# A change to a kernel

A Trainium2 kernel in Tile. Each change is traced through the code before it is run; then its result is given, and at the end why.

## The inputs

From the reference program:

~~~python
D_MODEL = 1024
BATCH = 1
SEQ = 512
DEPTH = 1
ATTN_GROUPS = ((128, 1), (512, 4), (2048, 16))
N_ATTN_GROUPS = len(ATTN_GROUPS)
HEADS_PER_GROUP = 6
ATTN_HEADS = N_ATTN_GROUPS * HEADS_PER_GROUP
HEAD_DIM = 64
ATTN_WIDTH = ATTN_HEADS * HEAD_DIM
ATTN_OUT_WIDTH = HEADS_PER_GROUP * HEAD_DIM
REL_BUCKETS = 32
REL_MAX_DISTANCE = 2048
POOL_WINDOWS = (2, 4, 8, 16)
POOL_WIDTH = D_MODEL
POOL_GROUP = POOL_WIDTH // len(POOL_WINDOWS)
SSD_INNER = D_MODEL
SSD_HEAD_DIM = 64
SSD_HEADS = SSD_INNER // SSD_HEAD_DIM
SSD_GROUPS = 2
SSD_STATE = 128
SSD_CONV = 4
SSD_CHUNK = 128
SSD_XBC = SSD_INNER + 2 * SSD_GROUPS * SSD_STATE
D_FF = 2816
FFN_CONV = 3
N_BRANCH = 3
NORM_EPS = 1e-6
IN_SPLIT_SIZES = (ATTN_WIDTH, ATTN_WIDTH, ATTN_WIDTH, POOL_WIDTH, SSD_INNER, SSD_XBC, SSD_HEADS, N_BRANCH * D_MODEL)
IN_WIDTH = sum(IN_SPLIT_SIZES)
kernel_name = "hybrid_gated_dilattn_pool_ssd_trunk"
~~~

The reference program's inputs, by name, type and shape:

~~~text
x: float32 [1, 512, 1024]
rel_bias: float32 [32, 18]
ln1_g: float32 [1, 1024]
w_in: float32 [1, 1024, 10128]
b_gate: float32 [1, 3072]
w_a: float32 [1, 384, 1024]
pool_w: float32 [1, 4, 256, 256]
pool_scale: float32 [1, 1024]
w_b: float32 [1, 1024, 1024]
ssd_conv_w: float32 [1, 4, 1536]
ssd_conv_b: float32 [1, 1536]
ssd_dt_bias: float32 [1, 16]
ssd_a_log: float32 [1, 16]
ssd_d: float32 [1, 16]
ssd_norm_w: float32 [1, 1024]
w_c: float32 [1, 1024, 1024]
w_o: float32 [1, 1024, 1024]
ln2_g: float32 [1, 1024]
ffn_w_up: float32 [1, 1024, 5632]
ffn_conv_w: float32 [1, 3, 5632]
ffn_conv_b: float32 [1, 5632]
ffn_w_down: float32 [1, 2816, 1024]
final_g: float32 [1024]
~~~

## The kernel

This version passes the check below. Parts that the changes do not touch are left out, as marked.

~~~python
import math
from contextlib import ExitStack
import numpy as np
import concourse.bass as bass
import concourse.tile as tile
from concourse import mybir
from concourse._compat import with_exitstack
F32 = mybir.dt.float32
F32R = mybir.dt.float32r
AF = mybir.ActivationFunctionType
OP = mybir.AluOpType
AX = mybir.AxisListType
P = 128
S = 512
D = 1024
KD = D // P
EPS = 1e-6
HEADS = 6
DH = 64
AW = 1152
GROUPS = ((128, 1), (512, 4), (2048, 16))
BUCKETS = 32
MAXDIST = 2048
NEG = -1e30
SH = 16
DFF = 2816
KF = DFF // P
C_Q, C_K, C_V = 0, AW, 2 * AW
C_POOL = 3 * AW
C_Z = C_POOL + D
C_XBC = C_Z + D
C_DT = C_XBC + 1536
C_GATE = C_DT + SH
R_OFF = (0, 384, 640)
R_LEN = (384, 256, 256)
R_ALL = 896
STEPS = (1, 1, 4)
def _bucket(dist):
    half = BUCKETS // 2
    if dist < half:
        return dist
    large = half + int(math.log(dist / half) / math.log(MAXDIST / half) * (BUCKETS - half))
    return min(large, BUCKETS - 1)
def _constants():
    eye = np.eye(P, dtype=np.float32)
    tri = np.triu(np.ones((P, P), np.float32))
    hot = np.zeros((BUCKETS + 1, R_ALL), np.float32)
    for (window, dil), off, n, zero, step in zip(GROUPS, R_OFF, R_LEN, (255, 127, 127), STEPS):
        for j in range(n):
            rel = (zero - j) // step
            if (zero - j) % step == 0 and 0 <= rel <= window // dil:
                hot[_bucket(rel * dil), off + j] = 1.0
            else:
                hot[BUCKETS, off + j] = NEG
    ramp = np.ones((4, 16), np.float32)
    for g in range(4):
        w = 2 << g
        for t in range(w):
            ramp[g, t] = w / (t + 1.0)
    return {"c_eye": eye, "c_tri": tri, "c_hot": hot, "c_ramp": ramp}
class Job:
    def __init__(self, parts, k, c, body):
        self.parts, self.k, self.c, self.body = parts, k, c, body
        self.raw = self.split = None
        self.late = self.short = False
@with_exitstack
def trunk(ctx: ExitStack, tc, out, x, rel_bias, ln1_g, w_in, b_gate, w_a, pool_w, pool_scale, w_b,
          ssd_conv_w, ssd_conv_b, ssd_dt_bias, ssd_a_log, ssd_d, ssd_norm_w, w_c, w_o, ln2_g,
          ffn_w_up, ffn_conv_w, ffn_conv_b, ffn_w_down, final_g, c_eye, c_tri, c_hot, c_ramp):
    nc = tc.nc
    act, dve, pool, pe, sp = nc.scalar, nc.vector, nc.gpsimd, nc.tensor, nc.sync
    x, w_in, w_a, w_b, w_c, w_o = x[0], w_in[0], w_a[0], w_b[0], w_c[0], w_o[0]
    w_up, w_down = ffn_w_up[0], ffn_w_down[0]
    out = out[0]
    cpool = ctx.enter_context(tc.tile_pool(name="const", bufs=1))
    rows = ctx.enter_context(tc.tile_pool(name="rows", bufs=1))
    wraw = ctx.enter_context(tc.tile_pool(name="wraw", bufs=2))
    wspl = ctx.enter_context(tc.tile_pool(name="wspl", bufs=2))
    upool = ctx.enter_context(tc.tile_pool(name="upool", bufs=1))
    big = ctx.enter_context(tc.tile_pool(name="big", bufs=NBIG))
    alp = ctx.enter_context(tc.tile_pool(name="alp", bufs=6))
    tiny = ctx.enter_context(tc.tile_pool(name="tiny", bufs=8))
    psum = ctx.enter_context(tc.tile_pool(name="psum", bufs=4, space=bass.MemoryType.PSUM))
    dram = ctx.enter_context(tc.tile_pool(name="dram", bufs=1, space=bass.MemoryType.DRAM))
    if ORDERED:
        ctx.enter_context(tc.manual_schedule(engines=ORDERED))
    def T(name, dt=F32, shape=(P, S)):
        return big.tile(list(shape), dt, name=name, tag="t")
    def A(name):
        return alp.tile([P, S], F32, name=name, tag="al")
    def MM(name):
        return psum.tile([P, S], F32, name=name, tag="mm")
    def SM(name):
        return psum.tile([P, S], F32, name=name, tag="sm")
    def small(name, shape, dt=F32):
        return tiny.tile(list(shape), dt, name=name, tag="tiny")
    eye = cpool.tile([P, P], F32, name="eye")
    tri = cpool.tile([P, P], F32, name="tri")
    ones = cpool.tile([P, P], F32, name="ones")
    waiting, running = [], []
    second = []
    def flush():
        while second:
            second.pop(0)()
    def step():
        flush()
        for it in list(running):
            try:
                next(it)
            except StopIteration:
                running.remove(it)
        if waiting:
            it = waiting.pop(0)
            running.append(it)
            try:
                next(it)
            except StopIteration:
                running.remove(it)
    def after(n, it):
        for _ in range(n):
            yield
        yield from it
    def finish():
        while waiting or running:
            step()
    def fetch(job, cuts=1):
        raw = job.raw = wraw.tile([P, job.k, job.c], F32, name="raw", tag="raw")
        at = 0
        for src in job.parts:
            n = src.shape[-1] // cuts
            for i in range(cuts):
                sp.dma_start(raw[:, :, at:at + n], src[:, :, i * n:(i + 1) * n])
                at += n
    def split(job, cuts=1, later=False, eng=None, halves=False):
        k, c = job.k, job.c
        h = wspl.tile([P, k, c], F32R, name="wh", tag="wh")
        l = wspl.tile([P, k, c], F32R, name="wl", tag="wl")
        w = c // cuts
        job.split = h, l
        def high(i):
            o = slice(i * w, (i + 1) * w)
            act.copy(h[:, :, o], job.raw[:, :, o])
        def low(i):
            o = slice(i * w, (i + 1) * w)
            (eng or dve).tensor_tensor(l[:, :, o], job.raw[:, :, o], h[:, :, o].bitcast(F32),
                                       OP.subtract)
        def lows():
            for i in range(cuts):
                low(i)
                yield
# ... lines 151 to 159 left out
        for _ in lows():
            pass
    def wsrc(w, k0, k1, c0, c1):
        return w[k0 * P:k1 * P, c0:c1].rearrange("(k p) c -> p k c", p=P)
    def mm3(ps, wh, wl, xh, xl, ks, first=True, last=True, flip=False):
        n, total = 0, 3 * len(ks)
        for a, b in ((wh, xh), (wh, xl), (wl, xh)):
            for k in ks:
                l, r = (b(k), a(k)) if flip else (a(k), b(k))
                pe.matmul(ps, l, r, start=first and n == 0, stop=last and n == total - 1)
                n += 1
    def chunk_a(ps, ws, j, xh, xl, ks, lo=0, hi=S, k0=0):
        wh, wl = ws
        mm3(ps[:, lo:hi], lambda k: wh[:, k0 + k, j * P:(j + 1) * P],
            lambda k: wl[:, k0 + k, j * P:(j + 1) * P],
            lambda k: xh(k)[:, lo:hi], lambda k: xl(k)[:, lo:hi], ks)
    def jobs_a(w, c0, count, xh, xl, nk, evac, width=256):
        per = width // P
        for i in range(0, count, per):
            def body(ws, i=i):
                for j in range(per):
                    ps = MM("pa")
                    chunk_a(ps, ws, j, xh, xl, range(nk))
                    evac(i + j, ps)
                    if nk > 4 or j % 2:
                        step()
            yield Job([wsrc(w, 0, nk, c0 + i * P, c0 + i * P + width)], nk, width, body)
    def jobs_b(parts_of, c, xh, xl, nk, evac, kstep=4, mk=None, blocks=range(4), tail=0,
               turn_over=False):
        acc = {}
        starts = list(range(0, nk, kstep))
        held = []
        def use(k0, k1, ws, tb):
            wh, wl = ws
            mm3(acc[tb][:, :c], lambda k: wh[:, k - k0, :], lambda k: wl[:, k - k0, :],
                lambda k: xh(k, tb), lambda k: xl(k, tb), range(k0, k1),
                k0 == 0, k1 == nk, flip=True)
        for n, k0 in enumerate(starts):
            k1 = min(nk, k0 + kstep)
            def body(ws, n=n, k0=k0, k1=k1):
                if n == 0:
                    for tb in blocks:
                        acc[tb] = (mk or MM)("pb")
                late = n >= len(starts) - tail
                if late:
                    held.append((k0, k1, ws))
                if late and n < len(starts) - 1:
                    return
                for tb in blocks:
                    for a in (held if late else [(k0, k1, ws)]):
                        use(*a, tb)
                    if k1 == nk:
                        evac(tb, acc[tb])
                    if tb % 2:
                        step()
            job = Job(parts_of(k0, k1), k1 - k0, c, body)
            job.short = len(blocks) < 4
            if turn_over and n == len(starts) - 1:
                job.late = True
                def body(ws, job=job, inner=body):
                    late_split.append(job.prepare(later=True))
                    inner(ws)
                job.body = body
            yield job
    def rstd_of(ss, cols, n):
        sq, v, r, t, r2 = (small(nme, [P, cols]) for nme in ("sq", "v", "r", "rt", "r2"))
        dve.tensor_scalar(v, ss, 1.0 / n, EPS, OP.mult, OP.add)
        act.activation(sq, v, AF.Sqrt)
        dve.reciprocal(r, sq)
        if cols == 1:
            dve.scalar_tensor_tensor(t, r, v, r, OP.mult, OP.mult)
        else:
            dve.tensor_mul(t, r, r)
            dve.tensor_mul(t, t, v)
        dve.tensor_scalar(t, t, -0.5, 1.5, OP.mult, OP.add)
        dve.tensor_mul(r2, t, r)
        return r2
    def squares(eng, src, ss):
        junk = T("junk")
        if eng is act:
            act.activation(junk, src, AF.Square, accum_out=ss)
        else:
            dve.scalar_tensor_tensor(junk, src, 1.0, src, OP.mult, OP.mult, accum_out=ss)
    def grow(src):
        g = rows.tile([P, D], F32, name="grow", tag="grow")
        sp.dma_start(g, src.partition_broadcast(P))
        return g
    def norm_turn(us, uh, ul, tb):
        for h in range(2):
            ps = SM("uT")
            for j in range(4):
                pe.transpose(ps[:, j * P:(j + 1) * P], us[h][:, j * P:(j + 1) * P], eye)
            pv = ps.rearrange("p (j t) -> p j t", j=4)
            hh = uh[:, 4 * h:4 * h + 4, tb * P:(tb + 1) * P]
            act.copy(hh, pv)
            dve.tensor_sub(ul[:, 4 * h:4 * h + 4, tb * P:(tb + 1) * P], pv, hh.bitcast(F32))
    def norm_early(t, g):
        ss, v0, xg = small("ss", [P, 1]), cpool.tile([P, 1], F32, name=f"v0_{len(V0)}"), T("xg")
        squares(act, t, ss)
        dve.tensor_scalar(v0, ss, 1.0 / D, EPS, OP.mult, OP.add)
        pool.tensor_tensor(xg, t, g[:, :S], OP.mult)
        V0.append(v0)
        return v0, xg
    def norm_late(t, g, v0, outs):
        ss, v, sq, r, rt = (small(n, [P, 1]) for n in ("ss", "v", "sq", "r", "rt"))
# ... lines 265 to 273 left out
        for o, src in outs(xg):
            dve.tensor_scalar(o, src, r, rt, OP.mult, OP.mult)
    V0 = []
    uh = upool.tile([P, KD, S], F32R, name="uh", tag="uh")
    ul = upool.tile([P, KD, S], F32R, name="ul", tag="ul")
    def uhk(k):
        return uh[:, k, :]
    def ulk(k):
        return ul[:, k, :]
    def columns(specs, name):
        total = sum(n for _, n in specs)
        r = T(name + "r")
        c = cpool.tile([P, total], F32, name=name)
        at, offs = 0, []
        for src, n in specs:
            sp.dma_start(r[at:at + n, :P], src)
            offs.append(at)
            at += n
        def turn():
            ps = SM(name + "p")
            pe.transpose(ps[:, :total], r[:total, :P], eye[:total, :total])
            dve.tensor_copy(c, ps[:, :total])
        return c, offs, turn
    bias = []
    def bias_rows():
# ... lines 299 to 302 left out
        sp.dma_start(hot[1][:BUCKETS + 1, :R_ALL - S], c_hot[:, S:])
        def part(tiles, lo, n):
            i = lo // S
            return tiles[i][:, lo - i * S:lo - i * S + n]
        def rows():
            rv = [T(f"rv{i}") for i in range(2)]
            rd = dram.tile([HEADS, R_ALL], F32, name="rdram")
# ... lines 310 to 332 left out
    def bias_of(g, h):
        if g == 0:
            return bias[h // 2][:, (h % 2) * 256:(h % 2) * 256 + 256]
        o = 256 * (g - 1) + (h % 2) * P
        return bias[3 + h // 2][:, o:o + P]
    def perm(ap, g):
        return ap if g == 0 else ap.rearrange("p (j r) -> p r j", r=4)
    def grouped(ap, g):
        return ap.rearrange("p (r j) -> p r j", r=4)[:, :, ::-1]
    def blocked(ap, g):
        return ap.rearrange("p (r j) -> p r j", r=4) if g == 0 else perm(ap, g)
    def plain(ap, g):
        return ap if g == 0 else ap.rearrange("p (r j) -> p r j", r=4)
    dtr = cpool.tile([P, 4, SH], F32, name="dtr")
    V, QK, OT, NM, LS = {}, {}, {}, {}, {}
    def v_jobs(g):
        extra = SH if g == 0 else 0
        def parts(k0, k1):
            c = C_V + 384 * g
            r = [wsrc(w_in, k0, k1, c, c + 384)]
            if extra:
                r.append(wsrc(w_in, k0, k1, C_DT, C_DT + SH))
            return r
        def evac(tb, ps):
            t = T(f"v{g}")
            (act.copy if tb % 2 else dve.tensor_copy)(t[:, :384], ps[:, :384])
            if extra:
                dve.tensor_copy(dtr[:, tb, :], ps[:, 384:400])
            if g == 0:
                V[g, tb] = t
                return
            if tb == 0:
                for n in range(4):
                    V[g, n] = T(f"vr{g}")
            for n in range(4):
                sp.dma_start(V[g, n][32 * tb:32 * tb + 32, :384], t[n:P:4, :384])
# ... lines 369 to 372 left out
            def body(ws, i=i):
                for j, which in enumerate("qk"):
                    ps = MM("pqk")
                    chunk_a(ps, ws, j, uhk, ulk, range(KD))
                    t = T(f"{which}{g}")
                    if which == "q":
                        act.mul(grouped(t, g), blocked(ps, g), 0.125)
                    else:
                        dve.tensor_copy(plain(t, g), perm(ps, g))
                    QK[which, g, i] = t
                    step()
            cq, ck = C_Q + 384 * g + i * P, C_K + 384 * g + i * P
            yield Job([wsrc(w_in, 0, KD, cq, cq + P), wsrc(w_in, 0, KD, ck, ck + P)], KD, 256, body)
    def attend(g):
        nm = cpool.tile([P, 4, HEADS], F32, name=f"nm{g}")
        ls = cpool.tile([P, 4, HEADS], F32, name=f"ls{g}")
# ... lines 389 to 453 left out
        def stats():
            for src, store, nme in ((nm, NM, "nmT"), (ls, LS, "lsT")):
                ps = SM("pst")
                for n in range(4):
                    pe.transpose(ps[:HEADS, n * P:(n + 1) * P], src[:, n, :], eye)
                t = T(nme)
                dve.tensor_copy(blocked(t[:HEADS], g), grouped(ps[:HEADS], g))
                store[g] = t
            return
            yield
        for c in range(3):
            for nb, bank in enumerate(banks):
                for hh in range(2):
                    waiting.append(item(2 * c + hh, nb, bank))
        waiting.append(after(2, stats()))
    AO = []
    def combine():
# ... lines 471 to 486 left out
        wd = dram.tile([3, HEADS, S], F32, name="wd")
# ... lines 488 to 501 left out
    def split_o(c):
        for g in (1, 2):
            dve.tensor_tensor(OT[0, c], OT[0, c], OT[g, c], OP.add)
        ah, al = T("ah", F32R), T("al", F32R)
        act.copy(ah, OT[0, c])
        AO.append((ah, al))
        yield
        dve.tensor_sub(al, OT[0, c], ah.bitcast(F32))
    ramp = cpool.tile([P, 4, 16], F32, name="ramp")
    DP, YB = {}, {}
    def pool_evac(m, ps):
        g = m // 2
        w = 2 << g
        u = T("pu")
        act.copy(u, ps)
        cur, sh = u, 1
        while sh < w:
            nxt = T("psw")
            pool.tensor_tensor(nxt[:, sh:], cur[:, sh:], cur[:, :S - sh], OP.add)
            pool.tensor_copy(nxt[:, :sh], cur[:, :sh])
            cur, sh = nxt, sh * 2
        pool.tensor_tensor(cur[:, :w], cur[:, :w], ramp[:, g, :w], OP.mult)
        def later():
            yield
            d = T("pd")
            dve.scalar_tensor_tensor(d, cur, 1.0 / w, u, OP.mult, OP.subtract)
            dh, dl = T("pdh", F32R), T("pdl", F32R)
            act.copy(dh, d)
            dve.tensor_sub(dl, d, dh.bitcast(F32))
            DP[m] = (dh, dl)
        running.append(later())
    def pool_out_job():
        def body(ws):
            for m in range(8):
                g, j = m // 2, m % 2
                ps = MM("ppw")
                chunk_a(ps, ws, j, lambda k: DP[2 * g + k][0], lambda k: DP[2 * g + k][1], range(2),
                        k0=2 * g)
                yh, yl = T("ybh", F32R), T("ybl", F32R)
                sc = col[:, o_ps + m:o_ps + m + 1]
                act.mul(yh, ps, sc)
                dve.scalar_tensor_tensor(yl, ps, sc, yh.bitcast(F32), OP.mult, OP.subtract)
                YB[m] = (yh, yl)
                if m % 4 == 3:
                    step()
        yield Job([pool_w[0].rearrange("g (k p) d -> p (g k) d", p=P)], 8, 256, body)
    XS, YT, Y = {}, {}, {}
    def xbc_evac(m, ps):
        t = T("xcv")
        act.activation(t, ps, AF.Identity, bias=col[:, o_cb + m:o_cb + m + 1],
                       scale=col[:, o_cw + 36 + m:o_cw + 36 + m + 1])
        for k in range(3):
            sh = 3 - k
            dve.scalar_tensor_tensor(t[:, sh:], ps[:, :S - sh],
                                     col[:, o_cw + 12 * k + m:o_cw + 12 * k + m + 1],
                                     t[:, sh:], OP.mult, OP.add)
        XS[m] = t
    n16 = 4 * SH
    cst = {}
    def ssd_prep():
        f = lambda nme: cst.setdefault(nme, cpool.tile([P, n16], F32, name=nme))
        b16 = cst["b16"] = cpool.tile([P, 3, SH], F32, name="b16")
        for i, src in enumerate((ssd_dt_bias, ssd_a_log, ssd_d)):
            sp.dma_start(b16[:, i, :], src[0].partition_broadcast(P))
        yield
        v4 = lambda t: t.rearrange("p (a b) -> p a b", a=4)
        bc = lambda i: b16[:, i, :].unsqueeze(1).to_broadcast([P, 4, SH])
        xx, t, u, s, zz, dtv, a = (f(nme) for nme in ("dtx", "dtt", "dtu", "dts", "dtz", "dtv", "dta"))
        dve.tensor_tensor(v4(xx), dtr, bc(0), OP.add)
        dve.scalar_tensor_tensor(t, xx, -1.0, xx, OP.mult, OP.max)
        act.activation(t, t, AF.Exp, scale=-1.0)
        act.activation(b16[:, 1, :], b16[:, 1, :], AF.Exp)
        yield
        dve.tensor_scalar(u, t, 2.0, None, OP.add)
        dve.reciprocal(u, u)
        dve.tensor_mul(s, t, u)
        dve.tensor_mul(zz, s, s)
        dve.tensor_scalar(u, zz, 2.0 / 17, 2.0 / 15, OP.mult, OP.add)
        for d in (13, 11, 9, 7, 5, 3, 1):
            dve.tensor_mul(u, u, zz)
            dve.tensor_scalar(u, u, 2.0 / d, None, OP.add)
        dve.tensor_mul(u, u, s)
        dve.scalar_tensor_tensor(dtv, xx, 0.0, u, OP.max, OP.add)
        dve.scalar_tensor_tensor(v4(a), v4(dtv), -1.0, bc(1), OP.mult, OP.mult)
        yield
        yield
        ps = SM("pcs")
        pe.matmul(ps[:, :n16], tri, a, start=True, stop=True)
        pe.matmul(ps[:, n16:2 * n16], ones, a, start=True, stop=True)
        acs, tot, dec, ea = (f(nme) for nme in ("acs", "tot", "dec", "ea"))
        dve.tensor_copy(acs, ps[:, :n16])
        dve.tensor_copy(tot, ps[:, n16:2 * n16])
        dve.tensor_tensor(dec, tot, acs, OP.subtract)
        act.activation(dec, dec, AF.Exp)
        act.activation(tot, tot, AF.Exp)
        act.activation(ea, acs, AF.Exp)
        yield
        pt = SM("pact")
        for c in range(4):
            pe.transpose(pt[:SH, c * P:(c + 1) * P], acs[:, c * SH:(c + 1) * SH], eye)
        at = T("acst")
        dve.tensor_copy(at[:SH], pt[:SH])
        ad = cst["ad"] = dram.tile([SH, S], F32, name="ad")
        sp.dma_start(ad, at[:SH])
    def hb(t, c, h0, n=8):
        return t[:, c * SH + h0:c * SH + h0 + n].unsqueeze(2).to_broadcast([P, n, DH])
    def h3(t):
        return t.rearrange("p (h d) -> p h d", h=8)
    btok, prev, done = {}, {}, set()
    def btok_item(gi):
        ps = SM("pbt")
        for c in range(4):
            pe.transpose(ps[:, c * P:(c + 1) * P], XS[8 + gi][:, c * P:(c + 1) * P], eye)
        t = btok[gi] = T("btok")
        act.copy(t, ps)
        return
        yield
    def ssd_item(c, gi):
        cs = slice(c * P, (c + 1) * P)
        dtv, acs, dec, tot, ea, b16, ad = (cst[n] for n in ("dtv", "acs", "dec", "tot", "ea", "b16", "ad"))
        als = []
        for q in range(2):
            al = A("al")
            h0 = 8 * gi + 4 * q
            sp.dma_start(al.rearrange("p (h l) -> p h l", h=4), ad[h0:h0 + 4, cs].partition_broadcast(P))
            als.append(al)
        ps = SM("pxs")
        for j in range(4):
            pe.transpose(ps[:, j * P:(j + 1) * P], XS[4 * gi + j][:, cs], eye)
        xc, y = T("xc"), T("y")
        dve.tensor_tensor(h3(xc), h3(ps), hb(dtv, c, 8 * gi), OP.mult)
        dve.tensor_tensor(h3(y), h3(ps), b16[:, 2, 8 * gi:8 * gi + 8].unsqueeze(2)
                          .to_broadcast([P, 8, DH]), OP.mult)
        Y[c, gi] = y
        pcb = SM("pcb")
        pe.matmul(pcb[:, :P], XS[8 + gi][:, cs], XS[10 + gi][:, cs], start=True, stop=True)
        cbt = T("cbt", F32, (P, P))
        dve.tensor_tensor(cbt, pcb[:, :P], tri, OP.mult)
        if c < 3:
            xd = T("xd")
            pool.tensor_tensor(h3(xd), h3(xc), hb(dec, c, 8 * gi), OP.mult)
        yield
        for q in range(2):
            a3 = als[q].rearrange("p (h l) -> p h l", h=4)
            for j in range(4):
                i = c * SH + 8 * gi + 4 * q + j
                dve.tensor_scalar(a3[:, j, :], a3[:, j, :], acs[:, i:i + 1], 0.0, OP.subtract, OP.min)
            act.activation(als[q], als[q], AF.Exp)
        yield
        for q in range(2):
            a3 = als[q].rearrange("p (h l) -> p h l", h=4)
            dve.tensor_tensor(a3, a3, cbt.unsqueeze(1).to_broadcast([P, 4, P]), OP.mult)
        yield
        if c and c < 3:
            nw = T("st")
            pool.tensor_tensor(h3(nw), h3(prev[gi]), hb(tot, c, 8 * gi), OP.mult)
        yield
        py = SM("py")
        for q in range(2):
            for j in range(4):
                o = (4 * q + j) * DH
                pe.matmul(py[:, o:o + DH], als[q][:, j * P:(j + 1) * P], xc[:, o:o + DH],
                          start=True, stop=True)
        if c:
            po = SM("pyo")
            pe.matmul(po, XS[10 + gi][:, cs], prev[gi], start=True, stop=True)
            t = T("yo")
            dve.tensor_tensor(h3(t), h3(po), hb(ea, c, 8 * gi), OP.mult)
        dve.tensor_tensor(y, y, py, OP.add)
        if c:
            pool.tensor_tensor(y, y, t, OP.add)
        done.add((c, gi))
        if c < 3:
            pst = SM("pst")
            pe.matmul(pst, btok[gi][:, cs], xd, start=True, stop=True)
            if c == 0:
                nw = T("st")
                act.copy(nw, pst)
            else:
                dve.tensor_tensor(nw, nw, pst, OP.add)
            prev[gi] = nw
    def ssd_start():
        for m in (8, 9, 0, 1, 2, 3, 10, 4, 5, 6, 7, 11):
            act.activation(XS[m], XS[m], AF.Silu)
        for gi in range(2):
            waiting.append(btok_item(gi))
        for c, gi, gap in SSD_ORDER:
            waiting.append(ssd_item(c, gi))
            for _ in range(gap):
                waiting.append(iter(()))
        for c in range(3):
            waiting.append(split_o(c))
    ssg = cpool.tile([P, 8], F32, name="ssg")
    def z_jobs(gi):
        def evac(tb, ps):
            t = T("zs")
            act.activation(t, ps, AF.Silu)
            assert (tb, gi) in done
            y = Y[tb, gi]
            dve.tensor_tensor(y, y, t, OP.mult)
            squares(act, y, ssg[:, 4 * gi + tb:4 * gi + tb + 1])
        return jobs_b(lambda k0, k1: [wsrc(w_in, k0, k1, C_Z + S * gi, C_Z + S * gi + S)], S,
                      lambda k, tb: uh[:, k, tb * P:(tb + 1) * P],
                      lambda k, tb: ul[:, k, tb * P:(tb + 1) * P], KD, evac)
    def y_norm(gi):
        g = cst["norm_w"]
        r = rstd_of(ssg[:, 4 * gi:4 * gi + 4], 4, S)
        for tb in range(4):
            y = Y[tb, gi]
            dve.scalar_tensor_tensor(y, y, r[:, tb:tb + 1], g[:, gi * S:(gi + 1) * S],
                                     OP.mult, OP.mult)
        yield
        yield
        for j in range(4):
            ps = SM("pyt")
            for tb in range(4):
                pe.transpose(ps[:, tb * P:(tb + 1) * P], Y[tb, gi][:, j * P:(j + 1) * P], eye)
            yh, yl = T("yth", F32R), T("ytl", F32R)
            act.copy(yh, ps)
            dve.tensor_sub(yl, ps, yh.bitcast(F32))
            YT[4 * gi + j] = (yh, yl)
            if j % 2:
                yield
    MG, MH, SG = {}, {}, {}
    def gate_jobs(b, lo=0, hi=8):
        def evac(m, ps):
            s = SG[b, lo + m] = T("sg")
            o = o_bg + 8 * b + lo + m
            act.activation(s, ps, AF.Sigmoid, bias=col[:, o:o + 1])
        return jobs_a(w_in, C_GATE + b * D + lo * P, hi - lo, uhk, ulk, KD, evac)
    def branch_jobs(b, w, parts, nk, last=False):
        def evac(m, ps):
            s = SG[b, m]
            dve.tensor_tensor(s, s, ps, OP.mult)
            if m not in MG:
                MG[m] = s
                return
            (dve if last else pool).tensor_tensor(MG[m], MG[m], s, OP.add)
            if last:
                h, l = T("mgh", F32R), T("mgl", F32R)
                act.copy(h, MG[m])
                dve.tensor_sub(l, MG[m], h.bitcast(F32))
                MH[m] = (h, l)
        return jobs_a(w, 0, 8, lambda k: parts[k][0], lambda k: parts[k][1], nk, evac,
                      width=256 if nk > 4 else 512)
    X1 = {}
    nxt = {}
    late, late_split = [], []
    def load_x1():
        nxt["g2"] = grow(ln2_g[0])
        for tb in range(4):
            for h in range(2):
                t = X1[tb, h] = T("x1")
                sp.dma_start(t, x[tb * P:(tb + 1) * P, h * S:(h + 1) * S])
    def wo_jobs(pair, h):
        def evac(tb, ps):
            t = X1[tb, h]
            dve.tensor_tensor(t, t, ps, OP.add)
            if h == 0:
                nxt[tb] = norm_early(t, nxt["g2"])
                return
            if "uh" not in nxt:
                nxt["uh"] = upool.tile([P, KD, S], F32R, name="uh2", tag="uh")
                nxt["ul"] = upool.tile([P, KD, S], F32R, name="ul2", tag="ul")
            v0, xg0 = nxt[tb]
            us = [T("u0"), T("u1")]
            it = norm_late(t, nxt["g2"], v0, lambda xg1: ((us[0], xg0), (us[1], xg1)))
            next(it)
            def rest():
                next(it, None)
                yield
                norm_turn(us, nxt["uh"], nxt["ul"], tb)
            if pair == 0:
                r = rest()
                next(r)
                running.append(after(1, r))
            elif tb == 2:
                r2 = rest()
                next(r2)
                late.append(r2)
            else:
                late.append(rest())
                late_split.pop(0)()
        return jobs_b(lambda k0, k1: [wsrc(w_o, k0, k1, h * S, h * S + S)], S,
                      lambda k, tb: MH[k][0][:, tb * P:(tb + 1) * P],
                      lambda k, tb: MH[k][1][:, tb * P:(tb + 1) * P], KD, evac,
                      blocks=(2 * pair, 2 * pair + 1), turn_over=pair == 1 and h == 1)
    ACTS = {}
    ff = {}
    def ff_cols():
        ff["c0"], (ff["w0"],), t0 = columns([
            (ffn_conv_w[0].rearrange("k (c p) -> (k c) p", p=P)[0:128], 128)], "fcol0")
        ff["c1"], (ff["w1"], ff["b"]), t1 = columns([
            (ffn_conv_w[0].rearrange("k (c p) -> (k c) p", p=P)[128:132], 4),
            (ffn_conv_b[0].rearrange("(c p) -> c p", p=P), 44)], "fcol1")
        def turn():
            yield
            yield
            t0()
            t1()
        running.append(turn())
    def fw(k, m):
        i = 44 * k + m
        return ff["c0"][:, i:i + 1] if i < 128 else ff["c1"][:, i - 128:i - 127]
    HC = {}
    def up_evac(m, ps):
        t = HC[m] = T("hc")
        act.activation(t, ps, AF.Identity, bias=ff["c1"][:, ff["b"] + m:ff["b"] + m + 1], scale=fw(2, m))
        for k in range(2):
            sh = 2 - k
            dve.scalar_tensor_tensor(t[:, sh:], ps[:, :S - sh], fw(k, m), t[:, sh:], OP.mult, OP.add)
        if m < KF:
            act.activation(t, t, AF.Silu)
            return
        a = HC[m - KF]
        pool.tensor_tensor(a, a, t, OP.mult)
        def later():
            yield
            h, l = T("fh", F32R), T("fl", F32R)
            act.copy(h, a)
            dve.tensor_sub(l, a, h.bitcast(F32))
            ACTS[m - KF] = (h, l)
        running.append(later())
    def up_jobs():
        held = []
        def opening(job, half):
            def body(ws):
                uh2, ul2 = nxt["uh"], nxt["ul"]
                low = job.prepare(later=True) if half == 0 else None
                if half == 0:
                    next(late[1])
                pss = [MM("pu") for _ in range(2)]
                def product(a, b, i):
                    for j in range(2):
                        for k in range(KD):
                            pe.matmul(pss[j][:, :256], a[:, k, j * P:(j + 1) * P], b[:, k, :256],
                                      start=i + k == 0, stop=i == 2 and k == KD - 1)
                product(ws[0], uh2, 0)
                product(ws[0], ul2, 1)
                next(late.pop(0), None)
                if low:
                    low()
                product(ws[1], uh2, 2)
                for j in range(2):
                    held.append((ws, j, pss[j], KF * half + j))
                if half == 0:
                    return
                for n, (ws_, j, ps, m) in enumerate(held):
                    chunk_a(ps, ws_, j, lambda k: uh2[:, k, :], lambda k: ul2[:, k, :], range(KD), 256, S)
                    if n == 1:
                        job.prepare()
                    up_evac(m, ps)
                    step()
            return body
        for p in range(KF // 2):
            for half in range(2):
                def body(ws, p=p, half=half):
                    uh2, ul2 = nxt["uh"], nxt["ul"]
                    for j in range(2):
                        ps = MM("pu")
                        chunk_a(ps, ws, j, lambda k: uh2[:, k, :], lambda k: ul2[:, k, :], range(KD))
                        up_evac(KF * half + 2 * p + j, ps)
                        step()
                c = half * DFF + p * 256
                job = Job([wsrc(w_up, 0, KD, c, c + 256)], KD, 256, body)
                if p == 0:
                    job.late = True
                    job.body = opening(job, half)
                yield job
    fin = {}
    def down_jobs(h):
        def evac(tb, ps):
            t = X1[tb, h]
            dve.tensor_tensor(t, t, ps, OP.add)
            if h == 0:
                fin[tb] = norm_early(t, fin["g"])
                return
            v0, xg0 = fin[tb]
            for _ in norm_late(t, fin["g"], v0, lambda xg1: ((xg1, xg1), (xg0, xg0))):
                xg1 = _
            for i, o in ((1, xg1), (0, xg0)):
                sp.dma_start(out[tb * P:(tb + 1) * P, i * S:(i + 1) * S], o)
        return jobs_b(lambda k0, k1: [wsrc(w_down, k0, k1, h * S, h * S + S)], S,
                      lambda k, tb: ACTS[k][0][:, tb * P:(tb + 1) * P],
                      lambda k, tb: ACTS[k][1][:, tb * P:(tb + 1) * P], KF, evac,
                      mk=(MM, SM)[h], tail=2 if h else 0)
    class Call:
        def __init__(self, fn):
            self.fn = fn
    def program():
        yield from jobs_a(w_in, C_POOL, 8, uhk, ulk, KD, pool_evac)
        yield Call(lambda: waiting.append(rows_of_bias()))
        yield from gate_jobs(1)
        yield from pool_out_job()
        yield from branch_jobs(1, w_b, YB, 8)
        for g in range(3):
            yield from v_jobs(g)
            yield from qk_jobs(g)
            yield Call(lambda g=g: attend(g))
            if g == 0:
                yield Call(lambda: waiting.insert(5, ssd_prep()))
        yield Call(lambda: waiting.append(combine()))
        yield from jobs_a(w_in, C_XBC, 12, uhk, ulk, KD, xbc_evac)
        for i, job in enumerate(gate_jobs(0)):
            if i == 0:
                job.body = lambda ws, inner=job.body: (ssd_start(), inner(ws))
            yield job
        yield Call(lambda: cst.setdefault("norm_w", grow(ssd_norm_w[0])))
        many = {"a": branch_jobs(0, w_a, AO, 3), "g": gate_jobs(2),
                "Z": z_jobs(0), "z": z_jobs(1)}
        for token in MIX:
            if token in many:
                yield next(many[token])
            else:
                yield Call(lambda i=int(token): waiting.append(y_norm(i)))
        yield Call(finish)
        yield from branch_jobs(2, w_c, YT, 8, last=True)
        yield Call(load_x1)
        for pair in range(2):
            for h in range(2):
                yield from wo_jobs(pair, h)
            if pair == 0:
                yield Call(ff_cols)
        yield from up_jobs()
        yield Call(lambda: fin.setdefault("g", grow(final_g)))
        yield Call(finish)
        yield from down_jobs(0)
        yield from down_jobs(1)
    jobs = list(program())
    weights = [j for j in jobs if isinstance(j, Job)]
    xin, warm = {}, small("warm", [P, 1])
    dve.memset(ones, 1.0)
    dve.memset(warm, 1.0)
    act.activation(warm, warm, AF.Sqrt)
    first = [MM("pa") for _ in range(4)]
    def warm_up(n):
        for i in range(n):
            pe.matmul(first[3][:, :P], ones, ones, start=True, stop=True)
    def load_x(tb):
        for h in range(2):
            t = xin[tb, h] = T("xin")
            sp.dma_start(t, x[tb * P:(tb + 1) * P, h * S:(h + 1) * S])
    load_x(0)
    g8, g1 = T("g8"), cpool.tile([P, KD], F32, name="g1")
    sp.dma_start(g8[:KD, :P], ln1_g[0].rearrange("(k p) -> k p", p=P))
    sp.dma_start(eye, c_eye)
    load_x(1)
    fetch(weights[0], 2)
    fetch(weights[1])
    load_x(2)
    load_x(3)
    sp.dma_start(ramp, c_ramp.partition_broadcast(P))
    col, (o_cw, o_cb, o_bg, o_ps), turn = columns([
        (ssd_conv_w[0].rearrange("k (c p) -> (k c) p", p=P), 48),
        (ssd_conv_b[0].rearrange("(c p) -> c p", p=P), 12),
        (b_gate[0].rearrange("(c p) -> c p", p=P), 24),
        (pool_scale[0].rearrange("(c p) -> c p", p=P), 8)], "col")
    sp.dma_start(tri, c_tri)
    rows_of_bias = bias_rows()
    def row_squares(tb, ss, n=1, eng=dve):
        for i in range(n):
            squares(act, xin[tb + i, 0], ss[:, i:i + 1])
            squares(eng, xin[tb + i, 1], ss[:, n + i:n + i + 1])
        dve.tensor_tensor(ss[:, :n], ss[:, :n], ss[:, n:2 * n], OP.add)
        return ss[:, :n]
    def x_block(tb, k):
        return xin[tb, k // 4][:, (k % 4) * P:(k % 4 + 1) * P]
    def turned(k, lo, ps):
        hh = uh[:, k, lo:lo + 256]
        act.mul(hh, ps, g1[:, k:k + 1])
        dve.scalar_tensor_tensor(ul[:, k, lo:lo + 256], ps, g1[:, k:k + 1], hh.bitcast(F32),
                                 OP.mult, OP.subtract)
    def begin(n, lo, hi, between=lambda early: None):
        wh, wl = weights[n].split
        order = [(wh, uh, 0)]
# ... lines 977 to 992 left out
    def bank(k):
        return banks[k % 4][:, (k // 4) * 256:(k // 4) * 256 + 256]
    def turn_scale(tb, k):
        pe.matmul(bank(k)[:, tb * P:(tb + 1) * P], x_block(tb, k), diag[tb][:, :P], start=True, stop=True)
    for tb in range(2):
# ... lines 998 to 1013 left out
    for tb in (2, 3):
# ... lines 1015 to 1022 left out
    def turns(early):
        if not early:
            return
        for k in range(4):
            banks[k] = SM("uT")
        for k in range(KD):
            for tb in range(2):
                pe.transpose(bank(k)[:, tb * P:(tb + 1) * P], x_block(2 + tb, k), eye)
        for k in range(KD):
            turned(k, 256, bank(k))
# ... lines 1033 to 1040 left out
    for job in jobs:
        if not isinstance(job, Job):
            job.fn()
            continue
        flush()
        if n >= 2:
            def prepare(n=n, later=False):
                low = None
                if n + 1 < len(weights) and weights[n + 1].split is None:
                    if later or weights[n].short or not HALVES[0] <= n < HALVES[1]:
                        low = split(weights[n + 1], later=True)
                    else:
                        split(weights[n + 1], 2, halves=True)
                def rest():
                    for _ in low or ():
                        pass
                    for m in (n + 2, n + 3):
                        if m < len(weights) and weights[m].raw is None:
                            fetch(weights[m])
                if later:
                    return rest
                rest()
            if job.late:
                job.prepare = prepare
            else:
                prepare()
            job.body(job.split)
        n += 1
    finish()
from concourse.engine_type import EngineType
ORDERED = {EngineType.PE, EngineType.Activation, EngineType.DVE, EngineType.Pool}
NBIG = 59
HALVES = 0, 34
MIX = "gggZZ0gzz1aa"
SSD_ORDER = ((0, 0, 1), (1, 0, 1), (0, 1, 1), (2, 0, 1), (1, 1, 1), (3, 0, 1), (2, 1, 1), (3, 1, 1))
WARM = 12
_INS = ['x', 'rel_bias', 'ln1_g', 'w_in', 'b_gate', 'w_a', 'pool_w', 'pool_scale', 'w_b',
        'ssd_conv_w', 'ssd_conv_b', 'ssd_dt_bias', 'ssd_a_log', 'ssd_d', 'ssd_norm_w', 'w_c',
        'w_o', 'ln2_g', 'ffn_w_up', 'ffn_conv_w', 'ffn_conv_b', 'ffn_w_down', 'final_g']
def kernel(**inputs):
    import concourse.bacc as _bacc
    from concourse.bass_utils import run_bass_kernel_spmd as _run
    nc = _bacc.Bacc("TRN2", target_bir_lowering=False, num_devices=1, dynamic_dma_scratch_size=1024)
    arrays, args = {}, {}
    def put(name, a):
        a = np.ascontiguousarray(a)
        arrays[f"in_{name}_dram"] = a
        args[name] = nc.dram_tensor(f"in_{name}_dram", a.shape, mybir.dt.from_np(a.dtype),
                                    kind="ExternalInput").ap()
# ... lines 1090 to 1093 left out
    o = nc.dram_tensor("out_0_dram", (1, S, D), F32, kind="ExternalOutput").ap()
# ... lines 1095 to 1099 left out
~~~

## The check

Each version is built for the chip and then run in the instruction-level simulator with its race detector on. The run must end, and the outputs must be finite and agree with the reference within bounds. A version can fail by a data race, a semaphore race, a deadlock, NaN or inf, wrong values, a read of memory that it has not written, or a refusal by the build. The simulator fills memory that was never written with NaN and refuses most reads of bytes that still belong to an earlier tile. Tile gives a tile its slot at its first write; tiles of one tag take their slots in the order in which the code first writes them, while other ready work may be reordered; a deadlock over slots is found when the kernel is built.

## Change 1, to the kernel above

~~~diff
--- before.py
+++ after.py
@@ -79,6 +79,7 @@
     upool = ctx.enter_context(tc.tile_pool(name="upool", bufs=1))
     big = ctx.enter_context(tc.tile_pool(name="big", bufs=NBIG))
     alp = ctx.enter_context(tc.tile_pool(name="alp", bufs=6))
+    ypool = ctx.enter_context(tc.tile_pool(name="ypool", bufs=2))
     tiny = ctx.enter_context(tc.tile_pool(name="tiny", bufs=8))
     psum = ctx.enter_context(tc.tile_pool(name="psum", bufs=4, space=bass.MemoryType.PSUM))
     dram = ctx.enter_context(tc.tile_pool(name="dram", bufs=1, space=bass.MemoryType.DRAM))
@@ -547,7 +548,12 @@
         yield Job([pool_w[0].rearrange("g (k p) d -> p (g k) d", p=P)], 8, 256, body)
     XS, YT, Y = {}, {}, {}
     def xbc_evac(m, ps):
-        t = T("xcv")
+        if m < 8:
+            if m % 4 == 0:
+                Y[m // 4] = ypool.tile([P, 4, S], F32, name="xs", tag="xs")
+            t = Y[m // 4][:, m % 4, :]
+        else:
+            t = T("xcv")
         act.activation(t, ps, AF.Identity, bias=col[:, o_cb + m:o_cb + m + 1],
                        scale=col[:, o_cw + 36 + m:o_cw + 36 + m + 1])
         for k in range(3):
@@ -560,10 +566,16 @@
     cst = {}
     def ssd_prep():
         f = lambda nme: cst.setdefault(nme, cpool.tile([P, n16], F32, name=nme))
-        b16 = cst["b16"] = cpool.tile([P, 3, SH], F32, name="b16")
-        for i, src in enumerate((ssd_dt_bias, ssd_a_log, ssd_d)):
+        b16 = cpool.tile([P, 2, SH], F32, name="b16")
+        for i, src in enumerate((ssd_dt_bias, ssd_a_log)):
             sp.dma_start(b16[:, i, :], src[0].partition_broadcast(P))
-        yield
+        dr, gr = T("dr"), T("gr")
+        sp.dma_start(dr[:8, S - 2:], ssd_d[0].rearrange("(c h) -> c h", h=2))
+        sp.dma_start(gr[:8, :P], ssd_norm_w[0].rearrange("(c p) -> c p", p=P))
+        yield
+        dve.tensor_copy(dr[:8, :P].rearrange("p (h d) -> p h d", h=2),
+                        dr[:8, S - 2:].unsqueeze(2).to_broadcast([8, 2, DH]))
+        dgc = cst["dgc"] = cpool.tile([P, 16], F32, name="dgc")
         v4 = lambda t: t.rearrange("p (a b) -> p a b", a=4)
         bc = lambda i: b16[:, i, :].unsqueeze(1).to_broadcast([P, 4, SH])
         xx, t, u, s, zz, dtv, a = (f(nme) for nme in ("dtx", "dtt", "dtu", "dts", "dtz", "dtv", "dta"))
@@ -588,21 +600,26 @@
         ps = SM("pcs")
         pe.matmul(ps[:, :n16], tri, a, start=True, stop=True)
         pe.matmul(ps[:, n16:2 * n16], ones, a, start=True, stop=True)
-        acs, tot, dec, ea = (f(nme) for nme in ("acs", "tot", "dec", "ea"))
+        for i, r in enumerate((dr, gr)):
+            pe.transpose(ps[:, 2 * n16 + 8 * i:2 * n16 + 8 * i + 8], r[:8, :P], eye[:8, :8])
+        dve.tensor_copy(dgc, ps[:, 2 * n16:2 * n16 + 16])
+        acs, tot, dec = (f(nme) for nme in ("acs", "tot", "dec"))
         dve.tensor_copy(acs, ps[:, :n16])
         dve.tensor_copy(tot, ps[:, n16:2 * n16])
         dve.tensor_tensor(dec, tot, acs, OP.subtract)
         act.activation(dec, dec, AF.Exp)
         act.activation(tot, tot, AF.Exp)
-        act.activation(ea, acs, AF.Exp)
         yield
         pt = SM("pact")
         for c in range(4):
             pe.transpose(pt[:SH, c * P:(c + 1) * P], acs[:, c * SH:(c + 1) * SH], eye)
-        at = T("acst")
+        at, et = T("acst"), T("east")
         dve.tensor_copy(at[:SH], pt[:SH])
         ad = cst["ad"] = dram.tile([SH, S], F32, name="ad")
         sp.dma_start(ad, at[:SH])
+        act.activation(et[:SH], pt[:SH], AF.Exp)
+        ed = cst["ed"] = dram.tile([SH, S], F32, name="ed")
+        sp.dma_start(ed, et[:SH])
     def hb(t, c, h0, n=8):
         return t[:, c * SH + h0:c * SH + h0 + n].unsqueeze(2).to_broadcast([P, n, DH])
     def h3(t):
@@ -618,21 +635,25 @@
         yield
     def ssd_item(c, gi):
         cs = slice(c * P, (c + 1) * P)
-        dtv, acs, dec, tot, ea, b16, ad = (cst[n] for n in ("dtv", "acs", "dec", "tot", "ea", "b16", "ad"))
+        dtv, acs, dec, tot, ad, ed = (cst[n] for n in ("dtv", "acs", "dec", "tot", "ad", "ed"))
         als = []
         for q in range(2):
             al = A("al")
             h0 = 8 * gi + 4 * q
             sp.dma_start(al.rearrange("p (h l) -> p h l", h=4), ad[h0:h0 + 4, cs].partition_broadcast(P))
             als.append(al)
+        if c:
+            ea = T("ea")
+            for i in range(2):
+                h0 = 8 * gi + i
+                sp.dma_start(ea[DH * i:DH * i + DH].rearrange("p (j l) -> p j l", j=4),
+                             ed[h0:h0 + 8 - i:2, cs].partition_broadcast(DH))
         ps = SM("pxs")
         for j in range(4):
             pe.transpose(ps[:, j * P:(j + 1) * P], XS[4 * gi + j][:, cs], eye)
-        xc, y = T("xc"), T("y")
+        xc = T("xc")
         dve.tensor_tensor(h3(xc), h3(ps), hb(dtv, c, 8 * gi), OP.mult)
-        dve.tensor_tensor(h3(y), h3(ps), b16[:, 2, 8 * gi:8 * gi + 8].unsqueeze(2)
-                          .to_broadcast([P, 8, DH]), OP.mult)
-        Y[c, gi] = y
+        y = Y[gi][:, :, cs]
         pcb = SM("pcb")
         pe.matmul(pcb[:, :P], XS[8 + gi][:, cs], XS[10 + gi][:, cs], start=True, stop=True)
         cbt = T("cbt", F32, (P, P))
@@ -657,19 +678,23 @@
             pool.tensor_tensor(h3(nw), h3(prev[gi]), hb(tot, c, 8 * gi), OP.mult)
         yield
         py = SM("py")
-        for q in range(2):
-            for j in range(4):
-                o = (4 * q + j) * DH
-                pe.matmul(py[:, o:o + DH], als[q][:, j * P:(j + 1) * P], xc[:, o:o + DH],
-                          start=True, stop=True)
+        for j in range(4):
+            for i in range(2):
+                o, lo = (2 * j + i) * DH, (2 * j + i) % 4 * P
+                pe.matmul(py[DH * i:DH * i + DH, j * P:(j + 1) * P], xc[:, o:o + DH],
+                          als[j // 2][:, lo:lo + P], start=True, stop=True)
+        by_j = lambda t: t.rearrange("p (j l) -> p j l", j=4)
         if c:
             po = SM("pyo")
-            pe.matmul(po, XS[10 + gi][:, cs], prev[gi], start=True, stop=True)
-            t = T("yo")
-            dve.tensor_tensor(h3(t), h3(po), hb(ea, c, 8 * gi), OP.mult)
-        dve.tensor_tensor(y, y, py, OP.add)
-        if c:
-            pool.tensor_tensor(y, y, t, OP.add)
+            for j in range(4):
+                pe.matmul(po[:, j * P:(j + 1) * P], prev[gi][:, j * P:(j + 1) * P], XS[10 + gi][:, cs],
+                          start=True, stop=True)
+            dve.tensor_tensor(ea, po, ea, OP.mult)
+            dve.tensor_tensor(ea, ea, py, OP.add)
+        for j in range(4):
+            m = 4 * gi + j
+            dve.scalar_tensor_tensor(y[:, j, :], y[:, j, :], cst["dgc"][:, m:m + 1],
+                                     by_j(ea if c else py)[:, j, :], OP.mult, OP.add)
         done.add((c, gi))
         if c < 3:
             pst = SM("pst")
@@ -691,37 +716,49 @@
                 waiting.append(iter(()))
         for c in range(3):
             waiting.append(split_o(c))
-    ssg = cpool.tile([P, 8], F32, name="ssg")
+    SQ = {0: [], 1: []}
     def z_jobs(gi):
-        def evac(tb, ps):
+        def evac(j, ps):
             t = T("zs")
             act.activation(t, ps, AF.Silu)
-            assert (tb, gi) in done
-            y = Y[tb, gi]
-            dve.tensor_tensor(y, y, t, OP.mult)
-            squares(act, y, ssg[:, 4 * gi + tb:4 * gi + tb + 1])
-        return jobs_b(lambda k0, k1: [wsrc(w_in, k0, k1, C_Z + S * gi, C_Z + S * gi + S)], S,
-                      lambda k, tb: uh[:, k, tb * P:(tb + 1) * P],
-                      lambda k, tb: ul[:, k, tb * P:(tb + 1) * P], KD, evac)
+            running.append(gated(gi, j, t))
+        return jobs_a(w_in, C_Z + S * gi, 4, uhk, ulk, KD, evac)
+    def gated(gi, j, z):
+        yield
+        while (3, gi) not in done:
+            yield
+        y = Y[gi][:, j, :]
+        dve.tensor_tensor(y, y, z, OP.mult)
+        sq = T("sq")
+        act.activation(sq, y, AF.Square)
+        yield
+        SQ[gi].append(sq)
+        if len(SQ[gi]) > 1:
+            (dve if len(SQ[gi]) == 4 else pool).tensor_tensor(SQ[gi][0], SQ[gi][0], sq, OP.add)
     def y_norm(gi):
-        g = cst["norm_w"]
-        r = rstd_of(ssg[:, 4 * gi:4 * gi + 4], 4, S)
+        while len(SQ[gi]) < 4:
+            yield
+        ps = SM("pss")
         for tb in range(4):
-            y = Y[tb, gi]
-            dve.scalar_tensor_tensor(y, y, r[:, tb:tb + 1], g[:, gi * S:(gi + 1) * S],
-                                     OP.mult, OP.mult)
-        yield
-        yield
+            pe.matmul(ps[:, tb:tb + 1], SQ[gi][0][:, tb * P:(tb + 1) * P], ones[:, :1],
+                      start=True, stop=True)
+        r = rstd_of(ps[:, :4], 4, S)
+        dg = T("dg")
+        dve.tensor_tensor(dg.rearrange("p (b t) -> p b t", b=4), eye.unsqueeze(1).to_broadcast([P, 4, P]),
+                          r.unsqueeze(2).to_broadcast([P, 4, P]), OP.mult)
+        yield
+        ps = SM("prb")
+        pe.matmul(ps, ones, dg, start=True, stop=True)
         for j in range(4):
-            ps = SM("pyt")
-            for tb in range(4):
-                pe.transpose(ps[:, tb * P:(tb + 1) * P], Y[tb, gi][:, j * P:(j + 1) * P], eye)
+            y, m = Y[gi][:, j, :], 4 * gi + j
+            dve.scalar_tensor_tensor(y, y, cst["dgc"][:, 8 + m:9 + m], ps, OP.mult, OP.mult)
             yh, yl = T("yth", F32R), T("ytl", F32R)
-            act.copy(yh, ps)
-            dve.tensor_sub(yl, ps, yh.bitcast(F32))
-            YT[4 * gi + j] = (yh, yl)
+            act.copy(yh, y)
+            YT[m] = (yh, yl)
             if j % 2:
                 yield
+                for q in (m - 1, m):
+                    dve.tensor_sub(YT[q][1], Y[gi][:, q % 4, :], YT[q][0].bitcast(F32))
     MG, MH, SG = {}, {}, {}
     def gate_jobs(b, lo=0, hi=8):
         def evac(m, ps):
@@ -906,7 +943,6 @@
             if i == 0:
                 job.body = lambda ws, inner=job.body: (ssd_start(), inner(ws))
             yield job
-        yield Call(lambda: cst.setdefault("norm_w", grow(ssd_norm_w[0])))
         many = {"a": branch_jobs(0, w_a, AO, 3), "g": gate_jobs(2),
                 "Z": z_jobs(0), "z": z_jobs(1)}
         for token in MIX:
@@ -1069,7 +1105,7 @@
     finish()
 from concourse.engine_type import EngineType
 ORDERED = {EngineType.PE, EngineType.Activation, EngineType.DVE, EngineType.Pool}
-NBIG = 59
+NBIG = 52
 HALVES = 0, 34
 MIX = "gggZZ0gzz1aa"
 SSD_ORDER = ((0, 0, 1), (1, 0, 1), (0, 1, 1), (2, 0, 1), (1, 1, 1), (3, 0, 1), (2, 1, 1), (3, 1, 1))
~~~

### Trace

1. The hunks in order.
 - New SBUF pool `ypool`, bufs=2.
 - `xbc_evac`: m 0..7 write views of two `[P, 4, S]` tiles `Y[0]`, `Y[1]` (tag "xs"); m 8..11 keep `T("xcv")`.
 - `ssd_prep`: `b16` shrinks to two rows; `dr`, `gr` (tag "t") are loaded and turned into `dgc` [P,16]; `ea` goes; `et` and DRAM `ed` come.
 - `ssd_item`: `ea` becomes a DMA-loaded tile, products come out channel-major, and y is updated in place.
 - `z_jobs`, `gated`, `y_norm`: channel-major gate, sums of squares in `SQ`, a diagonal matmul to broadcast rstd.
 - The `norm_w` row load is removed.
 - `NBIG` 59 -> 52, so tag "t" of `big` has 52 slots.

2. Space for `ypool`. Two tiles of 4*512*4 = 8192 bytes add 16384 per partition; seven fewer big slots remove 14336. The printed large pools now total: wraw 16384, wspl 32768, upool 32768, big 52*2048 = 106496, alp 12288, rows 4096, ypool 16384, sum 221184. Against 229376 less the 1024 of scratch, about 7,000 remain. Printed constants: eye, tri, ones 1536; dtr 256; nm/ls 576; ramp 256; col 368; g1 32; fcol 704; ten dt-type tiles 2560; b16 128; dgc 64; eight v0, 256 if padded to 32 bytes. That is 6736, and tiny adds about 256, giving 6992. On the printed lines it fits with next to nothing to spare; constants in left-out lines cannot be counted.

3. `dgc` bytes. `dr[:8, S - 2:]` takes 16 values as 8x2 and the copy spreads each over 64 columns of `dr[:8, :P]`; source columns 510..511 and destination 0..127 are disjoint. The transpose gives partition p, column c the value D[2c + p//64], the head of channel 128c+p. `gr` gives norm weight 128c+p. PSUM columns 128..143 do not meet the two matmuls at 0..127, and no group there accumulates, so cleared written-bits cost nothing.

4. Do the `ea` rows name the right heads? For i=0 the slice is 8gi : 8gi+8 : 2, four heads; for i=1 it is 8gi+1 : 8gi+8 : 2, also four. At gi=1, i=1 the stop is 16 = SH. The two DMAs fill partitions 0..63 and 64..127. `ed` is written in the same section as `ad`, before any item reads it.

5. Products. For j=3, i=1 the head is 7, `als[3 // 2]` is als[1] and lo is 3*128, the same head's block. Output is `py[64:128, 384:512]` with M=64, K=128. The Trainium skill's TensorE page puts column tiles at output start partitions 0/32/64/96, so 64 is legal. Each product is a single start-and-stop matmul, so bit clearing over a bank harms nothing. `po` contracts state with `XS[10 + gi]` into channel by token, which matches.

6. In-place y: item (c, gi) transposes columns `cs` of the four views first, then overwrites only those columns. No other item reads those columns of XS 0..7; `btok` and the products use XS 8..11. The hazard closes on the `pxs` transposes, which Tile sees as earlier readers of the tile.

7. Does the gate wait for ever in Python? From `ssd_start`, (3,0) is the 13th waiting entry and ends four steps later, at step 17. Z evacuations precede steps 15..18; `gated` yields until `(3, gi) not in done` is false. `y_norm(0)` starts about step 22, would spin until four squares are listed, and the third and last add is emitted in the same turn as the fourth append. The loop ends. The diagonal matmul gives r[t, b] in column 128b+t, matching y's token axis.

8. What does 52 slots of tag "t" mean in the SSD phase? Live near step 17: MG 8, OT 9, SG 14, XS 3, btok 1, zs 3, prev 2, item tiles about 6, total about 46. That phase is within 52. The same question has to be put to every later user of tag "t", since the 16 tiles saved (8 xcv, 8 y) are saved only here.

9. The feed-forward phase. `t = X1[tb, h] = T("x1")` makes 8 tiles, and `down_jobs` still does `t = X1[tb, h]`, so all 8 live through `up_jobs`. Each `ACTS[m - KF] = (h, l)` makes two tiles for m - KF = 0..21, read only in `down_jobs`, which starts after `Call(finish)`. First trip: HC[0], HC[1], HC[22], HC[23] sit beside 8, harmless. Middle, after p=4: 8 + 20 = 28 held. After p=9: 8 + 40 = 48 held.

10. Last trip, p=10. Half 0 writes HC[20], HC[21]: 50. HC[42] takes the 51st and is released after the pool multiply; HC[43] likewise: 50. `later` for 20 writes h and l: 52, then a=HC[20] is released: 51. `later` for 21 has `act.copy(h, a)`: 52. Then `dve.tensor_sub(l, a, h.bitcast(F32))` first-writes l while it reads both a and h. It needs a 53rd slot: 8 + 44 + HC[21] = 53.

11. Could another release come first? `X1[tb, 0]` and `X1[tb, 1]` have their last use in down evacuations. Every `ACTS` tile is read again by `down_jobs(1)`, and `down_jobs(0)` cannot end without ACTS[21], whose l is the blocked tile; PE is in `ORDERED`. HC[21] is freed only by the blocked instruction. So no slot can ever free.

12. The next place is tighter still: `down_jobs(0)` keeps 44 + 8 and `norm_early` adds four retained `xg` plus `junk`, at least 56. With 59 both counts fitted; with 52 neither does.

13. Weighing. The arithmetic, operands and ordering of the new SSD path close in steps 3 to 7. The slot shortage in step 10 does not depend on schedule or on left-out lines. The small space margin in step 2 is only a possible refusal. The forecast is a slot deadlock found at build, at the last low-part tile of the up projection.

Verdict before the run: it deadlocks (chance of passing: 4 in 100).

### Result

The version deadlocked.

~~~text
DeadlockException: Deadlock detected!
Tile raw_7205 (needed by I-7206, InstDMACopy from kernel.py::133) is waiting for a slot of tag 'raw' (without tag= or offset=, a tile's tag is its name) of pool 'wraw' (bufs=2); all of that tag's slots are held by raw_7059, raw_7129.
Tile fl_7198 (needed by I-7200, InstTensorTensor from kernel.py::859) is waiting for a slot of tag 't' of pool 'big' (bufs=52); all of that tag's slots are held by fh_5791, fh_5831, fh_5931, fh_5971, fh_6071, fh_6111, fh_6211, fh_6251, fh_6351, fh_6391, fh_6491, fh_6531, fh_6631, fh_6671, fh_6771, fh_6811, fh_6911, fh_6951, fh_7051, fh_7091, fh_7191, fh_7197, fl_5792, fl_5832, fl_5932, fl_5972, fl_6072, fl_6112, fl_6212, fl_6252, fl_6352, fl_6392, fl_6492, fl_6532, fl_6632, fl_6672, fl_6772, fl_6812, fl_6912, fl_6952, fl_7052, fl_7092, fl_7192, hc_7120, x1_5120, x1_5122, x1_5124, x1_5126, x1_5 [cut]
If the tiles on a line above must be live at the same time, raise bufs= for their tag or give some of them another tag.
  line 1131, in kernel: with tile.TileContext(nc) as tc:
~~~

## Trying a fix

Step 10 found it: `fl_7198`, the 53rd tile, waits while the printed part of the cut holder list shows 22 `fh`, 21 `fl`, `hc_7120` and `x1` tiles. `raw_7205` is a separate wait. `X1` must leave "t", using the finished `Y` pair's 16384 bytes; that also mends step 12.

~~~diff
--- before.py
+++ after.py
@@ -787,7 +787,8 @@
     def load_x1():
         nxt["g2"] = grow(ln2_g[0])
+        xs = [ypool.tile([P, 4, S], F32, name=f"x1_{h}", tag="xs") for h in range(2)]
         for tb in range(4):
             for h in range(2):
-                t = X1[tb, h] = T("x1")
+                t = X1[tb, h] = xs[h][:, tb, :]
                 sp.dma_start(t, x[tb * P:(tb + 1) * P, h * S:(h + 1) * S])
     def wo_jobs(pair, h):
~~~

The up peak falls from 53 to 45 of 52, and `down_jobs(0)` needs about 49. `down_jobs(1)` likely adds short-lived tiles freed by output DMAs. No space is added. `Y` has its last reads before `finish` returns, ahead of `load_x1`, so the "xs" slots can turn over. The remaining risk is a left-out use of `t` that refuses a view, or wrong values in the new SSD path, never run yet. Chance of passing: 85 in 100.

The patched version passed the check.

The pass confirms that 52 slots suffice with `X1` in `ypool`, and that the pools and the new SSD path pass; the patched version was not run on a chip. The patch cures the shortage. The `X1` loads must wait for the last reads of `Y`, whose slots they take. "`raw_7205` is a separate wait" is likely false: its slots likely wait on work behind the stuck subtraction. Demand in `down_jobs(1)` was partly a guess at left-out lines.

## Why change 1 failed

The code and the message give the rule: a slot returns only after its tile's last use, and an instruction that lacks a slot for its output also keeps its inputs' slots. Other tiles cannot help when their last readers need that output or are ordered behind work that does. `NBIG = 59` covered these same lines before the change; some of the seven slots given up for SSD tiles were still wanted after those tiles had died.

On a chip. The build stops while the instructions are being ordered, so no program exists and nothing reaches a chip.

The trace in hindsight. Steps 9 to 11 decided it, and they hold. Step 12 is false in "four retained `xg` plus `junk`, at least 56": `X1[tb, 0]` has no reader after `norm_early`, so each `xg` replaces an `x1`, and the peak in `down_jobs(0)` is 44 + 8 + `xg` + `junk` = 54. Its conclusion stands, 54 over 52, within 59. The patched version brings that place to 44 + 4 + `junk` = 49.

Step 8's "about 46" was an estimate partly resting on left-out lines, and step 2's margin rested on printed lines only. The patched version keeps both the pools and the SSD phase and passed, which settles that both fit, not the figures.

To carry over. When a change lowers a pool's slot count because one phase needs fewer tiles, recount the live tiles of every other phase using that tag, including the last trip where an instruction's inputs and output are held together.
